# A change to a kernel

A Trainium2 kernel in Tile. Each change is traced through the code before it is run; then its result is given, and at the end why.

## The inputs

From the reference program:

~~~python
D_MODEL = 2048
BATCH = 1
SEQ = 256
DEPTH = 1
CHUNK = 64
Q_BLOCK = 128
ROPE_THETA = 10000.0
NORM_EPS = 1e-6
N_HEADS = 16
N_KV_HEADS = 4
HEAD_DIM = 128
ATTN_WIDTH = N_HEADS * HEAD_DIM
KV_WIDTH = N_KV_HEADS * HEAD_DIM
TOPK_MAX = 256
N_IDX_HEADS = 16
IDX_DIM = 64
SSM_EXPAND = 2
SSM_WIDTH = SSM_EXPAND * D_MODEL
SSM_HEAD_DIM = 64
SSM_HEADS = SSM_WIDTH // SSM_HEAD_DIM
SSM_GROUPS = 8
SSM_STATE = 128
CONV_WIDTH = 4
CONV_CH = SSM_WIDTH + 2 * SSM_GROUPS * SSM_STATE
D_FF = -(-8 * D_MODEL // (3 * 256)) * 256
IN_SIZES = (ATTN_WIDTH, KV_WIDTH, KV_WIDTH, N_IDX_HEADS * IDX_DIM, IDX_DIM, N_IDX_HEADS, SSM_WIDTH, CONV_CH, SSM_HEADS)
IN_COLS = sum(IN_SIZES)
kernel_name = 'hybrid_dsa_ssd_block'
_drawn_inputs = setup_inputs
def setup_inputs(seed: int = 0) -> dict:
    key = jax.random.key(seed)
    ks = jax.random.split(key, 20)
    f32 = jnp.float32
    L = DEPTH
    def nrm(k, shape, fan_in):
        return jax.random.normal(k, shape, f32) * (fan_in ** -0.5)
    def gain(k, shape):
        return 1.0 + 0.02 * jax.random.normal(k, shape, f32)
    dt0 = jnp.exp(jax.random.uniform(ks[8], (L, SSM_HEADS), f32, minval=math.log(1e-3), maxval=math.log(1e-1)))
    return {
        'x': jax.random.normal(ks[0], (BATCH, SEQ, D_MODEL), f32),
        'w_in': nrm(ks[1], (L, D_MODEL, IN_COLS), D_MODEL),
        'w_gate': nrm(ks[2], (L, D_MODEL, 2 * D_MODEL), D_MODEL),
        'w_attn_branch': nrm(ks[3], (L, ATTN_WIDTH, D_MODEL), ATTN_WIDTH),
        'w_ssm_branch': nrm(ks[4], (L, SSM_WIDTH, D_MODEL), SSM_WIDTH),
        'w_out': nrm(ks[5], (L, D_MODEL, D_MODEL), D_MODEL),
        'conv_w': nrm(ks[6], (L, CONV_WIDTH, CONV_CH), CONV_WIDTH),
        'conv_b': 0.02 * jax.random.normal(ks[7], (L, CONV_CH), f32),
        'dt_bias': dt0 + jnp.log(-jnp.expm1(-dt0)),
        'a_log': jnp.log(jax.random.uniform(ks[9], (L, SSM_HEADS), f32, minval=1.0, maxval=16.0)),
        'd_skip': 1.0 + 0.1 * jax.random.normal(ks[10], (L, SSM_HEADS), f32),
        'g_ssm_norm': gain(ks[11], (L, SSM_WIDTH)),
        'g_mix': gain(ks[12], (L, D_MODEL)),
        'g_ffn': gain(ks[13], (L, D_MODEL)),
        'w_ffn_in': nrm(ks[14], (L, D_MODEL, 2 * D_FF), D_MODEL),
        'w_ffn_out': nrm(ks[15], (L, D_FF, D_MODEL), D_FF),
        'g_final': gain(ks[16], (D_MODEL,)),
    }
def setup_inputs(seed=0):
    import zlib
    import numpy as np
    out = dict(_drawn_inputs(seed))
    spreads = {}
    factors = {'conv_b': 3.793, 'g_ssm_norm': 5.338, 'g_ffn': 4.174, 'g_final': 2.904}
    for name, (base, spread) in spreads.items():
        noise = np.random.default_rng([zlib.crc32(name.encode()), seed]).standard_normal(out[name].shape)
        drawn = base * np.exp(spread * noise) if base else spread * noise
        out[name] = __import__('jax').numpy.asarray(drawn.astype(out[name].dtype))
    for name, factor in factors.items():
        out[name] = (out[name] * factor).astype(out[name].dtype)
    return out
~~~

## The kernel

This version passes the check below. Parts that the changes do not touch are left out, as marked.

~~~python
import math
from contextlib import ExitStack, nullcontext
import concourse.bass as bass
import concourse.tile as tile
from concourse import mybir
from concourse._compat import with_exitstack
F32 = mybir.dt.float32
F32R = mybir.dt.float32r
AF = mybir.ActivationFunctionType
ALU = mybir.AluOpType
AX = mybir.AxisListType
P = 128
S = 256
T = S // P
D = 2048
KT = D // P
HD = 128
NH = 16
NKV = 4
NIDX = 16
IDX = 64
TOPK = 64
W_SSM = 4096
GROUPS = 8
SH = 64
HPG = SH // GROUPS
DFF = 5632
NPAIR = DFF // 512
EPS = 1e-6
NEG_VIS = -3.0e38
NEG_SEL = -3.4028e38
NEG_BIAS = -1.0e30
PAIR_GROUPS = ((0, 4, (1, 1, 1, 0)), (4, 8, (1, 1, 1, 0)), (8, 11, None))
QUADS = (1, 1, 1, 0)
MIXES = (
    ((0, 0, 0, 0), ()),
    ((1, 1, 0, 0), ((2, 0), (2, 1), (0, 0), (1, 0), (0, 1), (1, 1), (3, 0), (3, 1))),
    ((1, 1, 1, 0), ((3, 0), (3, 1), (0, 0), (1, 0), (2, 0), (0, 1), (1, 1), (2, 1))),
    ((1, 1, 1, 0), ((3, 0), (3, 1), (0, 1), (0, 0), (1, 0), (2, 0), (1, 1), (2, 1))),
)
START = 4
THREE = (10,)
FOUR = (16,)
NHL = 5
AHEAD = 60
PLAIN = 2
def mix_of(block):
    return MIXES[0 if block < PLAIN else 2 if block in THREE else 3 if block in FOUR else 1]
BANK, FREES, LATER = range(3)
C_GM = 0
C_CW = 16
C_CB = 208
C_GF = 256
C_GS = 272
C_DS = 304
C_N = 336
K_ID = 0
K_TRI = 128
K_T = 256
K_CA = 256
K_SA = 384
K_CI = 512
K_SI = 576
K_V0 = 640
K_V1 = 768
K_N = 1024
@with_exitstack
def hybrid_block(ctx, tc, xt, x, consts, cols, heads, gfin, w_a, w_i, w_m, w_g, w_ab, w_sb, w_o, w_f1, w_f2, out):
    nc = tc.nc
    cp = ctx.enter_context(tc.tile_pool(name="cp", bufs=1))
    wraw = ctx.enter_context(tc.tile_pool(name="wraw", bufs=3))
    whi = ctx.enter_context(tc.tile_pool(name="whi", bufs=NHL))
    wlo = ctx.enter_context(tc.tile_pool(name="wlo", bufs=NHL))
    big = ctx.enter_context(tc.tile_pool(name="big", bufs=11))
    mid = ctx.enter_context(tc.tile_pool(name="mid", bufs=8))
    ev = ctx.enter_context(tc.tile_pool(name="ev", bufs=4))
    sm = ctx.enter_context(tc.tile_pool(name="sm", bufs=2))
    smx_ctx = ctx.enter_context(ExitStack())
    smx = smx_ctx.enter_context(tc.tile_pool(name="smx", bufs=2))
    dp = ctx.enter_context(tc.tile_pool(name="dp", bufs=1, space=bass.MemoryType.DRAM))
    uop = smx_ctx.enter_context(tc.tile_pool(name="uop", bufs=1))
    pctx = ctx.enter_context(ExitStack())
    mm = pctx.enter_context(tc.tile_pool(name="mm", bufs=4, space=bass.MemoryType.PSUM))
    trp = pctx.enter_context(tc.tile_pool(name="trp", bufs=4, space=bass.MemoryType.PSUM))
    uid = [0]
    def nm(s):
        uid[0] += 1
        return f"{s}_{uid[0]}"
    def big_t(shape, dt=F32, name="b"):
        return big.tile(shape, dt, tag="s8", name=nm(name))
    def mid_t(shape, dt=F32, name="m"):
        return mid.tile(shape, dt, tag="s4", name=nm(name))
    def ev_t(shape, name):
        return ev.tile(shape, F32, tag="ev", name=nm(name))
    def tr_t(shape, name="tr"):
        return trp.tile(shape, F32, tag="tr", name=nm(name))
    def sd_t(shape, name="sd"):
        return trp.tile(shape, F32, tag="tr", name=nm(name))
    PRE = 3000
    hi_ops = []
    xt_sb = [big_t([P, 8, S], name="xt") for _ in range(2)]
    def load_xt(k0, k1):
        i = k0 // 8
        nc.sync.dma_start(xt_sb[i][:, k0 % 8 : k0 % 8 + k1 - k0, :], xt[:, k0:k1, :])
    kc = cp.tile([P, K_T], F32, name="kc")
    tabs = mid_t([P, K_N - K_T], name="tabs")
    colp = cp.tile([P, C_N], F32, name="colp")
    headp = cp.tile([SH, 2], F32, name="headp")
    ident = kc[:, K_ID : K_ID + P]
    tri = kc[:, K_TRI : K_TRI + P]
    neg_half = cp.tile([P, T], F32, name="neg_half")
    nc.gpsimd.memset(neg_half, -0.5)
    nc.scalar.activation(cp.tile([P, T], F32, name="early"), neg_half, AF.Copy)
    def ccol(base, i):
        return colp[:, base + i : base + i + 1]
    def rstd_of(ssq, n, name, eng=nc.gpsimd):
        w = ssq.shape[1]
        v = sm.tile([P, w], F32, tag="rv", name=nm("rv"))
        eng.tensor_scalar(v, ssq, 1.0 / n, EPS, ALU.mult, ALU.add)
        r = sm.tile([P, w], F32, tag=name, name=nm(name))
        nc.gpsimd.tensor_tensor(r, v, neg_half[:, :w], ALU.pow)
        q = sm.tile([P, w], F32, tag="rq", name=nm("rq"))
# ... lines 123 to 131 left out
    def hl_tiles():
        return whi.tile([P, 1024], F32R, tag="hi", name=nm("hi")), wlo.tile([P, 1024], F32R, tag="lo", name=nm("lo"))
    def gemm(w, first, N, nk, lhs, before=None, late=0):
        ps = [mm.tile([P, 512], F32, tag="mm", name=nm("mm")) if before is None else tr_t([P, 512], "mm") for _ in range(T)]
        held = []
        def one(t, kt, rh, rl):
            lh, ll = lhs(kt, t)
            o = ps[t][:, :N]
            nc.tensor.matmul(o, lh, rh, start=(kt == 0), stop=False)
            nc.tensor.matmul(o, lh, rl, start=False, stop=False)
            nc.tensor.matmul(o, ll, rh, start=False, stop=(kt == nk - 1))
        kt = 0
        for c in range(nk // 4):
            if before is not None:
                before(c)
            with tc.high_priority(PRE):
                raw = wraw.tile([P, 4, 512], F32, tag="raw", name=nm("raw"))
                rawf = raw.rearrange("p k n -> p (k n)")
                if before is None or c > 0:
                    nc.sync.dma_start(rawf[:, : 4 * N], w[first + c])
                else:
                    for q in range(2):
                        first_load = nc.sync.dma_start(rawf[:, q * N : (q + 1) * N], w[first][:, q * N : (q + 1) * N])
            if before is not None and c == 0:
                with tc.issue_after(first_load.ins):
                    before(0, 1)
                    with tc.high_priority(PRE):
                        nc.sync.dma_start(rawf[:, 2 * N : 4 * N], w[first][:, 2 * N : 4 * N])
            for h in range(2):
                src = rawf[:, 2 * h * N : 2 * (h + 1) * N]
                with tc.high_priority(PRE):
                    if nk - late <= kt < nk - 8:
                        hi, lo = mid_t([P, 1024], F32R, name="hi"), mid_t([P, 1024], F32R, name="lo")
                    else:
                        hi, lo = hl_tiles()
                    step = N if before is not None and kt == 0 else 2 * N
                    for q in range(0, 2 * N, step):
                        o = slice(q, q + step)
                        hi_ops.append(nc.scalar.activation(hi[:, o], src[:, o], AF.Copy))
                        nc.vector.tensor_tensor(lo[:, o], src[:, o], hi[:, o].bitcast(F32), ALU.subtract)
                for k in range(2):
                    rh = hi[:, k * N : (k + 1) * N]
                    rl = lo[:, k * N : (k + 1) * N]
                    for t in range(T):
                        if t > 0 and kt >= nk - late:
                            held.append((t, kt, rh, rl))
                        else:
                            one(t, kt, rh, rl)
                    kt += 1
        for a in held:
            one(*a)
        return ps
    def split(dst_hi, dst_lo, src, g=None):
        if g is None:
            nc.scalar.activation(dst_hi, src, AF.Copy)
            nc.vector.tensor_tensor(dst_lo, src, dst_hi.bitcast(F32), ALU.subtract)
        else:
            nc.scalar.activation(dst_hi, src, AF.Copy, scale=g)
            nc.vector.scalar_tensor_tensor(dst_lo, src, g, dst_hi.bitcast(F32), ALU.mult, ALU.subtract)
    def trans_split(src, dst_hi, dst_lo, gbase=None):
        for h in range(2):
            tp = tr_t([P, 2, S])
            for c in range(2):
                for t in range(T):
                    o = (2 * h + c) * P
                    nc.tensor.transpose(tp[:, c, t * P : (t + 1) * P], src(t, o), ident)
            if gbase is None:
                split(dst_hi[:, 2 * h : 2 * h + 2, :], dst_lo[:, 2 * h : 2 * h + 2, :], tp)
            else:
                for c in range(2):
                    k = 2 * h + c
                    split(dst_hi[:, k, :], dst_lo[:, k, :], tp[:, c, :], colp[:, gbase + k : gbase + k + 1])
    ua = [big_t([P, 2, 8, P], F32R, name="ua") for _ in range(4)]
    def xt_of(k):
        return xt_sb[k // 8][:, k % 8, :]
# ... lines 207 to 219 left out
    def lhs_u(k, t):
        q, j = divmod(k, 4)
        return ua[q][:, 0, 2 * j + t, :], ua[q][:, 1, 2 * j + t, :]
    def lhs_of(hi, lo):
        def f(k, t):
            i, j = divmod(k, 8)
            return hi[i][:, j, t * P : (t + 1) * P], lo[i][:, j, t * P : (t + 1) * P]
        return f
    def lhs_quads(tiles):
        def f(k, t):
            a = tiles[k // 4]
            return a[:, 0, k % 4, t * P : (t + 1) * P], a[:, 1, k % 4, t * P : (t + 1) * P]
        return f
    wzf = smx.tile([P, 512], F32, tag="rtmp", name="wz")[:, :256]
# ... lines 234 to 244 left out
    onec = cp.tile([P, 1], F32, name="onec")
    nc.gpsimd.memset(onec, 1.0)
    rstd = cp.tile([P, T], F32, name="rstd")
    def rs(t):
        return rstd[:, t : t + 1]
    rope = smx.tile([P, 384], F32, tag="rope", bufs=1, name="rope")
    def rope_apply(dst, src, t, nh, half):
# ... lines 252 to 254 left out
        tmp = smx.tile([P, 512], F32, tag="rtmp", name=nm("rtmp"))
# ... lines 256 to 265 left out
        nc.vector.tensor_tensor(tv[:, :, 1, :], sv[:, :, 0, :], sb_, ALU.mult)
        nc.vector.tensor_tensor(dv[:, :, 0, :], dv[:, :, 0, :], tv[:, :, 0, :], ALU.subtract)
        nc.vector.tensor_tensor(dv[:, :, 1, :], dv[:, :, 1, :], tv[:, :, 1, :], ALU.add)
    widx = smx.tile([P, T, NIDX], F32, tag="widx", bufs=1, name="widx")
    dcols = cp.tile([P, 4, SH], F32, name="dcols")
    acum_d = dp.tile([SH, 384], F32, name="acum_d")
    kbd_h = mid_t([P, 2, S], F32R, name="kbdh")
    kbd_l = mid_t([P, 2, S], F32R, name="kbdl")
    isc = [cp.tile([P, P * (t + 1)], F32, name=f"isc{t}") for t in range(T)]
    inits = [tabs[:, K_V0 - K_T : K_V0 - K_T + P], tabs[:, K_V1 - K_T : K_V1 - K_T + S]]
    seen = [False] * T
    def operand_sums(f):
        sub = lambda o, a, b: nc.vector.tensor_tensor(o, a, b, ALU.subtract)
        nc.vector.tensor_tensor(f[:, 4, :], f[:, 1, :], f[:, 3, :], ALU.add)
        sub(f[:, 5, :], f[:, 4, :], f[:, 0, :])
        sub(f[:, 6, :], f[:, 2, :], f[:, 5, :])
        sub(f[:, 7, :], f[:, 0, :], f[:, 1, :])
    us = uop.tile([P, 2, 2, 3, P], F32R, name="us")
    us = [us[:, 0], us[:, 1]]
    uf = []
    for q in range(2):
        f = big_t([P, 8, P], name="uf")
        uf.append(f)
        for k in range(2):
            o = f[:, 2 * k : 2 * k + 2, :].rearrange("p t n -> p (t n)")
            nc.scalar.activation(o, xt_of(4 * q + k), AF.Copy, scale=ccol(C_GM, 4 * q + k))
        operand_sums(f)
        split(us[q][:, 0], us[q][:, 1], f[:, 4:7, :])
    manual = ctx.enter_context(ExitStack())
    manual.enter_context(tc.manual_schedule(engines={mybir.EngineType.PE, mybir.EngineType.Activation}))
    clock, events, count = [0], [], [0]
    sevens, closing = [False], [False]
    def plan_step(job, n):
        n, kind = n if isinstance(n, tuple) else (n, BANK)
        count[0] += 1
        events.append((clock[0] + n, count[0], kind, job))
    def advance(job):
        try:
            plan_step(job, next(job["steps"]))
        except StopIteration:
            job["done"] = True
    def job_of(steps):
        job = {"steps": steps, "done": False}
        advance(job)
        return job
    def finish(job, till=lambda: False):
        while not job["done"] and not till():
            events[:] = [e for e in events if e[3] is not job]
            advance(job)
    def tick(n):
        clock[0] += n
        flush()
        pump()
        fired = False
        for e in sorted(events, key=lambda e: e[:2]):
            if e[0] > clock[0] or e not in events or e[2] != FREES and sevens[0] or e[2] == BANK and (fired or closing[0]):
                continue
            events.remove(e)
            fired = fired or e[2] == BANK
            advance(e[3])
    chunks = []
    def mixed_chunks(w, first, N, mix):
        return [(w, first + 2 * q + part, N, bool(mix[0][q] and part == 0)) for q, part in mix[1]]
    for i in range(2 + GROUPS + 1 + NKV):
        chunks += [(w_m, 8 * i + c, 512, False) for c in range(8)] if i < PLAIN else mixed_chunks(w_m, 8 * i, 512, mix_of(i))
        if i == 2:
            chunks += mixed_chunks(w_i, 0, 384, MIXES[1])
        if 3 <= i <= 2 + GROUPS:
            chunks += [(w_sb, 4 * (i - 3) + c, 512, False) for c in range(4)]
    for i in range(2):
        chunks += mixed_chunks(w_g, 8 * i, 512, mix_of(15 + i))
    ready = {}
    room = [NHL]
    lows = []
    newest = [None]
    def flush():
        for f in lows:
            f()
        lows.clear()
    def feed():
        raws = []
        def load(n):
            w, i, N, _ = chunks[n]
            raw = wraw.tile([P, 4, 512], F32, tag="raw", name=nm("raw")).rearrange("p k n -> p (k n)")
            with tc.high_priority(PRE):
                nc.sync.dma_start(raw[:, : 4 * N], w[i])
            raws.append(raw)
        load(0)
        load(1)
        for n, (w, i, N, seven) in enumerate(chunks):
            raw = raws.pop(0)
            b = ready[n] = {}
            def part(src, *keys):
                w = src.shape[1]
                hi, lo = (v[:, :w] for v in hl_tiles())
                nc.scalar.activation(hi, src, AF.Copy)
                flush()
                def low():
                    newest[0] = nc.vector.tensor_tensor(lo, src, hi.bitcast(F32), ALU.subtract).ins
                lows.append(low)
                u = w // len(keys)
                for j, k in enumerate(keys):
                    b[k] = hi[:, j * u : (j + 1) * u], lo[:, j * u : (j + 1) * u]
            def ask():
                while room[0] == 0:
                    yield
                room[0] -= 1
            tile_of = lambda j, m=1: raw[:, j * N : (j + m) * N]
            if seven:
                yield from ask()
                flush()
                ta, tb = (mid_t([P, 1024], name="ts")[:, : 2 * N] for _ in range(2))
                nc.vector.tensor_tensor(ta, tile_of(2, 2), tile_of(1, 2), ALU.subtract)
                part(tile_of(0, 2), 0, 1)
                if n + 2 < len(chunks):
                    load(n + 2)
                yield from ask()
                part(ta, 4, 5)
                nc.vector.tensor_tensor(tb[:, :N], tile_of(3), ta[:, :N], ALU.subtract)
                nc.vector.tensor_tensor(tb[:, N:], tile_of(0), tb[:, :N], ALU.subtract)
                yield from ask()
                part(tb, 6, 7)
                yield from ask()
                part(tile_of(3), 3)
            else:
                for k in range(2):
                    yield from ask()
                    part(tile_of(2 * k, 2), k)
                    if k == 0 and n + 2 < len(chunks):
                        load(n + 2)
    feeder = feed()
    def pump():
        next(feeder, None)
    at = [0]
    def operand(n, key):
        if key not in ready.get(n, ()):
            pump()
        flush()
        return ready[n][key]
    def give():
        room[0] += 1
        pump()
    def products(ps, left, alloc, a, uses):
        begun = set()
        for c, b in uses:
            if c not in ps:
                ps[c] = alloc(c)
                begun.add(c)
        for x, part in ((a[0], 0), (a[0], 1), (a[1], 0)):
            for c, b in uses:
                left[c] -= 1
                nc.tensor.matmul(ps[c], x, b[part], start=c in begun, stop=left[c] == 0)
                begun.discard(c)
    def plain_chunk(ps, left, alloc, a_of, n, cuts, edge, done=None, close=False):
        steps = [(k, t) for k in range(2) for t in range(T)]
        if edge:
            steps.sort(key=lambda u: u[1])
        for k, t in steps:
            hi, lo = operand(n, k)
            products(ps, left, alloc, a_of(k, t), [((t, i), (hi[:, o : o + m], lo[:, o : o + m])) for i, (o, m) in enumerate(cuts)])
            if t == T - 1:
                give()
            if done is not None and k == 1:
                done(t)
            closing[0] = close and (k, t) >= (0, 1)
            tick(6)
        closing[0] = False
    def bank(n):
        return lambda c: mm.tile([P, 512], F32, tag="mm", name=nm("mm"))[:, :n]
    def plain(nk, N, lhs, done):
        ps = {}
        left = {(t, i): 3 * nk for t in range(T) for i in range(2)}
        for c in range(nk // 2):
            n = at[0]
            at[0] += 1
            first, last = c == 0, c == nk // 2 - 1
            plain_chunk(ps, left, bank(N), lambda k, t: lhs(2 * c + k, t), n, ((0, N), (N, N)), first or last,
                        (lambda t: done(t, ps[t, 0], ps[t, 1])) if last else None)
    last_add = [None]
    third = None
    def mixed(block=None, alloc=ev_t, N=512, scaled=False):
        mix, order = MIXES[1] if block is None else mix_of(block)
        n7 = sum(mix)
        left = {1: 3 * n7, 5: 3 * n7, 6: 3 * n7, 7: 3 * n7, (1, 1): 3 * (KT - 2 * n7)}
        left.update({c: 3 * (KT - n7) for c in ((0, 0), (0, 1), (1, 0))})
        ps, x = {}, {}
        get = lambda c: tr_t([P, 512], f"p{c}")[:, :N] if isinstance(c, int) else bank(N)(c)
        def add(o, i, v):
            last_add[0] = nc.vector.tensor_tensor(x[o], ps[i], x[v], ALU.add).ins
        def done(t):
            for i, o in enumerate(((1, 2), (3, 4))[t]):
                if i == 0 and scaled:
                    last_add[0] = nc.vector.scalar_tensor_tensor(x[o], ps[t, i], rs(t), x[o], ALU.mult, ALU.add).ins
                else:
                    add(o, (t, i), o)
        made = 0
        for j, (q, part) in enumerate(order):
            n = at[0]
            at[0] += 1
            if not (mix[q] and part == 0):
                k0 = 0 if not mix[q] and part == 0 else 4
                last = j == len(order) - 1
                if last and scaled:
                    for t in range(T):
                        nc.scalar.activation(x[2 * t + 1], x[2 * t + 1], AF.Copy, scale=rs(t))
                plain_chunk(ps, left, get, lambda k, t: op_u(q, k0 + 2 * k + t), n, ((0, N), (N, N)), j == 0 or last, done if last else None, j + 1 < len(order) and mix[order[j + 1][0]] and order[j + 1][1] == 0)
                continue
            finish(third if mix[2] else operands)
            sevens[0] = True
            made += 1
            for m, (c, l, r) in enumerate(((1, 0, 1), ((0, 0), 2, 0), (7, 1, 5), (5, 8, 4), (6, 9, 6), ((1, 0), 3, 7), ((0, 1), 12, 3))):
                products(ps, left, get, op_u(q, 13 if l == 1 and q == 2 else l), [(c, operand(n, r))])
                if m % 2 or m == 6:
                    give()
                if made == n7:
                    if c == 1:
                        xa, xb = alloc([P, T, 512], name="xa"), alloc([P, T, 512], name="xb")
                        x.update({1: xa[:, 0, :N], 3: xa[:, 1, :N], 2: xb[:, 0, :N], 4: xb[:, 1, :N]})
                        nc.scalar.activation(x[1], ps[1], AF.Copy)
                    elif c == 6:
                        add(2, 6, 1)
                        add(3, 7, 2)
                        add(4, 5, 3)
                        add(2, 5, 2)
                tick(3)
            sevens[0] = made < n7
        return (x[1], x[3]), (x[2], x[4])
    def index_pairs(tok, npair, h0):
        for pr in range(npair):
            tq = tr_t([P, S])
            for t in range(T):
                nc.tensor.transpose(tq[:, t * P : (t + 1) * P], tok[:, t, pr * P : (pr + 1) * P], ident)
            tmp = mid_t([P, 2, S], F32R, name="qtmp")
            qh, ql = tmp[:, 0, :], tmp[:, 1, :]
            nc.scalar.activation(qh, tq, AF.Copy)
            yield (3, FREES)
            nc.vector.tensor_tensor(ql, tq, qh.bitcast(F32), ALU.subtract)
            yield 15
            for t in range(T):
                n = P * (t + 1)
                dots = sd_t([P, 2, S])
                tt = slice(t * P, (t + 1) * P)
                nc.tensor.matmul(dots[:, :, :n], qh[:, tt], kbd_h[:, :, :n], start=True, stop=False)
                nc.tensor.matmul(dots[:, :, :n], qh[:, tt], kbd_l[:, :, :n], start=False, stop=False)
                nc.tensor.matmul(dots[:, :, :n], ql[:, tt], kbd_h[:, :, :n], start=False, stop=True)
                rl = smx.tile([P, 2, S], F32, tag="rtmp", name=nm("relu"))
                nc.scalar.activation(rl[:, :, :n], dots[:, :, :n], AF.Relu)
# ... lines 513 to 519 left out
    def head_steps():
        raw = big_t([P, T, 400], name="rawa")
        for t in range(T):
            nc.scalar.activation(raw[:, t, :], ps_a[t][:, :400], AF.Copy)
        yield (6, FREES)
        sq2 = sm.tile([P, T, 2], F32, tag="sq2", bufs=1, name="sq2")
        xin = [big_t([P, D], name="xin") for _ in range(T)]
        for t in range(T):
            nc.scalar.dma_start(xin[t], x[t * P : (t + 1) * P, :])
# ... lines 529 to 534 left out
        ssq = sm.tile([P, T], F32, tag="ssq", name="ssq_x")
# ... lines 536 to 542 left out
        yield (3, FREES)
        wk0 = mid_t([P, 1024], name="wk0")
        wk1 = mid_t([P, 1024], name="wk1")
        kdup = wk0[:, 0:256].rearrange("p (t n) -> p t n", t=T)
        dtok = wk0[:, 256:384].rearrange("p (t n) -> p t n", t=T)
# ... lines 548 to 559 left out
        tp = tr_t([P, S])
# ... lines 561 to 593 left out
        tp = tr_t([P, S])
# ... lines 595 to 604 left out
        tp = tr_t([P, 4, SH])
# ... lines 606 to 608 left out
    def operand_steps():
        for q, f in enumerate(uf):
            nc.scalar.activation(ua[q][:, 0, 1, :], f[:, 7, :], AF.Copy)
        yield (6, FREES)
        for q, f in enumerate(uf):
            nc.vector.tensor_tensor(ua[q][:, 1, 1, :], f[:, 7, :], ua[q][:, 0, 1, :].bitcast(F32), ALU.subtract)
    def third_steps():
# ... lines 616 to 629 left out
        yield (6, LATER)
    def op_u(q, i):
        if i < 8:
            return ua[q][:, 0, i, :], ua[q][:, 1, i, :]
        j = {8: 0, 9: 1, 12: 2, 13: 3}[i]
        return us[q][:, 0, j, :], us[q][:, 1, j, :]
    def index_steps(v):
# ... lines 637 to 646 left out
        for t in range(T):
            for r in range(TOPK // 8):
                m8 = sm.tile([P, 8], F32, tag="m8", name=nm("m8"))
# ... lines 650 to 654 left out
    for _ in range(3):
# ... lines 656 to 679 left out
    def convs(v, cb, dst):
        for n in range(2):
            yield 6
            yield from conv_steps(v[n], cb + n, dst[:, 4 * n : 4 * n + 4, :])
    bT = big_t([P, 8, S], name="bT")
    cT = big_t([P, 8, S], name="cT")
    def plain_u():
        xa, xb = ev_t([P, T, 512], name="xa"), ev_t([P, T, 512], name="xb")
        def done(t, *banks):
            for v, p in zip((xa, xb), banks):
                nc.scalar.activation(v[:, t, :], p, AF.Copy, scale=rs(t))
        plain(KT, 512, lhs_u, done)
        return (xa[:, 0, :], xa[:, 1, :]), (xb[:, 0, :], xb[:, 1, :])
    conv_b = job_of(convs(plain_u(), 8, bT))
    v = plain_u()
    operands = job_of(operand_steps())
    finish(conv_b)
    conv_c = job_of(convs(v, 10, cT))
    def paced(v):
        return nc.gpsimd.tensor_copy(sm.tile([P, 1], F32, tag="pace", bufs=1, name=nm("pace")), v[:, 0:1]).ins
    first_e = paced(v[0][0])
    first_x = []
    acc_d = dp.tile([S, D], F32, name="acc_d")
    def decay_steps(g, Es):
        for q in range(2):
            E = big_t([P, 4, 384], name="E")
# ... lines 706 to 715 left out
        cbm = smx.tile([P, 384], F32, tag="cbm", bufs=1, name=nm("cbm"))
# ... lines 717 to 732 left out
    def decay(g):
        Es = []
        decays[g] = Es, job_of(decay_steps(g, Es))
    def ssm_steps(g, xk, z, res):
# ... lines 737 to 778 left out
        yh = mid_t([P, 4, S], F32R, name="yh")
        yl = mid_t([P, 4, S], F32R, name="yl")
# ... lines 781 to 801 left out
        part = smx.tile([P, 512], F32, tag="rtmp", name=nm("ysq"))[:, :S]
# ... lines 803 to 807 left out
        sq = sm.tile([P, T], F32, tag="ssq", name=nm("ssq"))
        nc.vector.tensor_copy(sq, sqp)
        res.append(rstd_of(sq, 512, "rsg"))
    def ssm_out(g, job, res):
        finish(job, lambda: res)
        yh, yl = res[:2]
        for nb in range(0, 4, 2):
            part = big_t([P, T, 1024], name="sums")
            def done(t, *banks):
                finish(job)
                for n, p in enumerate(banks):
                    nc.scalar.activation(part[:, t, n * 512 : (n + 1) * 512], p, AF.Copy, scale=res[2][:, t : t + 1])
                d = acc_d[t * P : (t + 1) * P, nb * 512 : (nb + 2) * 512]
                if g == 0:
                    nc.gpsimd.dma_start(d, part[:, t, :])
                else:
                    nc.gpsimd.dma_start(d, part[:, t, :], accum_op=ALU.add)
# ... lines 825 to 844 left out
    def heads_T(tok, dst):
        for h in range(2):
            tp = tr_t([P, 2, S])
            for c in range(2):
                for t in range(T):
                    o = (2 * h + c) * P
                    nc.tensor.transpose(tp[:, c, t * P : (t + 1) * P], tok[:, t, o : o + P], ident)
            nc.scalar.activation(dst[:, 2 * h : 2 * h + 2, :], tp, AF.Copy)
            yield 6
    vh = big_t([P, 2, T, 512], F32R, name="vh")
    kTt = mid_t([P, 4, S], name="kT")
    def key_steps(k, v):
        kt_ = mid_t([P, T, 512], name="ktok")
        for t in range(T):
            rope_apply(kt_[:, t, :], k[t], t, 4, 64)
            yield (6, FREES)
            nc.scalar.activation(vh[:, 0, t, :], v[t], AF.Copy, scale=rs(t))
            yield (3, FREES)
            nc.vector.scalar_tensor_tensor(vh[:, 1, t, :], v[t], rs(t), vh[:, 0, t, :].bitcast(F32), ALU.mult, ALU.subtract)
            yield (3, FREES)
        yield 6
        yield from heads_T(kt_, kTt)
# ... lines 867 to 871 left out
    acc = [big_t([P, D], name="acc") for _ in range(T)]
    ya_hi = [big_t([P, 8, S], F32R, name="yah") for _ in range(2)]
    ya_lo = [big_t([P, 8, S], F32R, name="yal") for _ in range(2)]
    def attn_steps(j, q, sg):
# ... lines 876 to 884 left out
        for t in range(T):
# ... lines 886 to 898 left out
            mx = sm.tile([P, 4], F32, tag="mx", name=nm("mx"))
            top = nc.vector.tensor_reduce(mx, sc, AX.X, ALU.max, negate=True)
            den = sm.tile([P, 4], F32, tag="den", name=nm("den"))
# ... lines 902 to 914 left out
        def spread(t, s):
            tp = tr_t([P, 512])
            for h in range(4):
                nc.tensor.transpose(tp[:, h * P : (h + 1) * P], scs[t][0][:, h, s * P : (s + 1) * P], ident)
            pT = pTs[t, s] = mid_t([P, 2, 512], F32R, name="pT")
            nc.scalar.activation(pT[:, 0, :], tp, AF.Copy)
            yield (6, FREES)
            nc.vector.tensor_tensor(pT[:, 1, :], tp, pT[:, 0, :].bitcast(F32), ALU.subtract)
        def values(t):
            av = sd_t([P, 4, P], name="av")
            avf = av.rearrange("p h q -> p (h q)")
            jd = slice(j * HD, (j + 1) * HD)
            for s in range(t + 1):
                pT = pTs[t, s]
                nc.tensor.matmul(avf, vh[:, 0, s, jd], pT[:, 0, :], start=(s == 0), stop=False)
                nc.tensor.matmul(avf, vh[:, 0, s, jd], pT[:, 1, :], start=False, stop=False)
                nc.tensor.matmul(avf, vh[:, 1, s, jd], pT[:, 0, :], start=False, stop=(s == t))
            i, o = divmod(4 * j, 8)
            yh, yl = (v[i][:, o : o + 4, t * P : (t + 1) * P] for v in (ya_hi, ya_lo))
            nc.scalar.activation(yh, av, AF.Copy)
            yield (6, FREES)
            nc.vector.tensor_tensor(yl, av, yh.bitcast(F32), ALU.subtract)
        yield from spread(0, 0)
        yield 6
        yield from spread(1, 0)
        yield 6
        yield from spread(1, 1)
        yield 6
        yield from values(0)
        yield 6
        yield from values(1)
        yield (48, LATER)
        for t in range(T):
            a = acc[t][:, j * 512 : (j + 1) * 512]
            with tc.issue_after(top.ins):
                nc.vector.tensor_tensor(a, a, sg[t], ALU.mult)
    def load_acc(j):
        c = slice(j * 512, (j + 1) * 512)
        for t in range(T):
            nc.gpsimd.dma_start(acc[t][:, c], acc_d[t * P : (t + 1) * P, c])
    load_acc(0)
    for j in range(NKV):
        v = mixed(3 + GROUPS + j)
        if j + 1 < NKV:
            with tc.issue_after(paced(v[0][0])):
                load_acc(j + 1)
        attn = job_of(attn_steps(j, *v))
    sga = []
    for nb in range(0, 4, 2):
        gate = mixed(3 + GROUPS + NKV + nb // 2, ev_t if nb == 0 else mid_t)
        if nb == 2:
            finish(attn)
        for v in gate:
            for t in range(T):
                nc.scalar.activation(v[t], v[t], AF.Sigmoid, scale=rs(t))
            sga.append(v)
    manual.close()
    smx_ctx.close()
    xtra = [ctx.enter_context(tc.tile_pool(name="xtra", bufs=1, reuse_waits="tile"))]
    lhs_ya = lhs_of(ya_hi, ya_lo)
    mT = []
    for nb in range(4):
        ps = gemm(w_ab, 4 * nb, 512, KT, lhs_ya)
        sg = sga[nb]
        for t in range(T):
            a = acc[t][:, nb * 512 : (nb + 1) * 512]
            nc.vector.tensor_tensor(sg[t], ps[t], sg[t], ALU.mult)
            nc.vector.tensor_tensor(a, a, sg[t], ALU.add)
        m = big_t([P, 2, 4, S], F32R, name="mT")
        trans_split(lambda t, c: acc[t][:, nb * 512 + c : nb * 512 + c + P], m[:, 0], m[:, 1])
        mT.append(m)
    shifted = [None]
    def quad_steps(q):
        f = big_t([P, 16, P], name="opf")
        for h in range(2):
            tp = tr_t([P, 2, S])
            for c in range(2):
                for t in range(T):
                    o = (4 * q + 2 * h + c) * P
                    nc.tensor.transpose(tp[:, c, t * P : (t + 1) * P], h_sb[t][:, o : o + P], ident)
            for c in range(2):
                k = 2 * h + c
                shifted[0] = nc.scalar.activation(
                    f[:, 2 * k : 2 * k + 2, :], tp[:, c, :].rearrange("p (t n) -> p t n", t=T), AF.Copy, scale=ccol(C_GF, 4 * q + k)
                ).ins
        yield None
        sub = lambda o, a, b: nc.vector.tensor_tensor(o, a, b, ALU.subtract)
        pairs = f[:, 0:8, :].rearrange("p (k t) n -> p k t n", t=T)
        if QUADS[q]:
            nc.vector.tensor_tensor(f[:, 8, :], f[:, 1, :], f[:, 3, :], ALU.add)
            sub(f[:, 9, :], f[:, 8, :], f[:, 0, :])
            sub(f[:, 1, :], f[:, 0, :], f[:, 1, :])
            sub(f[:, 12, :], f[:, 2, :], f[:, 9, :])
            sub(f[:, 10:12, :], pairs[:, 2:4, 0, :], pairs[:, 2:4, 1, :])
        else:
            sub(f[:, 8:12, :], pairs[:, :, 0, :], pairs[:, :, 1, :])
        a = big_t([P, 2, 8, P], F32R, name="opa")
        b = mid_t([P, 2, 4, P], F32R, name="opb")
        split(a[:, 0], a[:, 1], f[:, 0:8, :])
        split(b[:, 0], b[:, 1], f[:, 8:12, :])
        if QUADS[q]:
            split(ext[:, q, 0, :], ext[:, q, 1, :], f[:, 12, :])
        def get(i):
            if i < 8:
                return a[:, 0, i, :], a[:, 1, i, :]
            if i < 12:
                return b[:, 0, i - 8, :], b[:, 1, i - 8, :]
            return ext[:, q, 0, :], ext[:, q, 1, :]
        yield get
    def halves(raw, cuts):
        out = {}
        for i, n in cuts:
            hi, lo = (v[:, : n * 512] for v in hl_tiles())
            src = raw[:, i : i + n, :].rearrange("p k n -> p (k n)")
            nc.scalar.activation(hi, src, AF.Copy)
            low = nc.vector.tensor_tensor(lo, src, hi.bitcast(F32), ALU.subtract)
            out["low"] = low.ins
            for j in range(n):
                out[i + j] = hi[:, j * 512 : (j + 1) * 512], lo[:, j * 512 : (j + 1) * 512]
        return out
    nts = [0]
    def fetch(w, i, seven):
        with tc.high_priority(PRE):
            raw = wraw.tile([P, 4, 512], F32, tag="raw", name=nm("raw"))
            nc.sync.dma_start(raw.rearrange("p k n -> p (k n)"), w[i])
            if not seven:
                return halves(raw, ((0, 2), (2, 2)))
            b = halves(raw, ((0, 2),))
            nts[0] += 1
            ta = mid_t([P, 2, 512], name="ta")
            tb = mid_t([P, 2, 512], name="tb") if nts[0] % 2 else xtra[0].tile([P, 2, 512], F32, tag="tb", name=nm("tb"))
            nc.vector.tensor_tensor(ta, raw[:, 2:4, :], raw[:, 1:3, :], ALU.subtract)
            nc.vector.tensor_tensor(tb[:, 0, :], raw[:, 3, :], ta[:, 0, :], ALU.subtract)
            b["last"] = nc.vector.tensor_tensor(tb[:, 1, :], raw[:, 0, :], tb[:, 0, :], ALU.subtract)
            for base, t in ((6, tb), (4, ta)):
                for j, v in halves(t, ((0, 2),)).items():
# ... lines 1051 to 1053 left out
            return b
    lhs_m = lhs_quads(mT)
    h_sb = [big_t([P, D], name="h") for _ in range(T)]
    ops = []
    ext = mid_t([P, 4, 2, P], F32R, name="opx")
    sq4 = sm.tile([P, T, 4], F32, tag="sq4", name="sq4_h")
    for nb in range(4):
        xr = ev_t([P, T, 512], "xr")
        for t in range(T):
            nc.gpsimd.dma_start(xr[:, t, :], x[t * P : (t + 1) * P, nb * 512 : (nb + 1) * 512])
        ps = gemm(w_o, 4 * nb, 512, KT, lhs_m)
# ... lines 1065 to 1079 left out
    ssq2 = sm.tile([P, T], F32, tag="ssq", name="ssq_h")
    nc.vector.tensor_reduce(ssq2, sq4, AX.X, ALU.add)
    rstd2 = cp.tile([P, T], F32, name="rstd2")
    nc.vector.tensor_copy(rstd2, rstd_of(ssq2, D, "rs0"))
    pctx.close()
    mm = ctx.enter_context(tc.tile_pool(name="mmf", bufs=7, space=bass.MemoryType.PSUM, reuse_waits="tile"))
    trp = ctx.enter_context(tc.tile_pool(name="trf", bufs=1, space=bass.MemoryType.PSUM, reuse_waits="tile"))
    sq5 = sm.tile([P, T, 5], F32, tag="sq5", bufs=1, name="sq5")
    def block7(w, first, quads, get, ahead=None, after=None):
        n7 = sum(quads)
        n1 = 4 * len(quads) - 2 * n7
        left = {i: 3 * n7 for i in (1, 6, 7)}
# ... lines 1092 to 1094 left out
        ps = {}
        def prod(i, a, b):
            start = i not in ps
            if start:
                ps[i] = tr_t([P, 512], "p8") if i == 8 else mm.tile([P, 512], F32, tag="mm", name=nm(f"p{i}"))
            with tc.issue_after(after) if i == 8 and start else nullcontext():
                for j, (x, y) in enumerate(((a[0], b[0]), (a[0], b[1]), (a[1], b[0]))):
                    left[i] -= 1
                    nc.tensor.matmul(ps[i], x, y, start=start and j == 0, stop=left[i] == 0)
        order = [(q, part) for q in range(len(quads)) for part in range(2)]
# ... lines 1105 to 1132 left out
    def act_ops(src, seven, ext):
        a = big_t([P, 2, 8, P], F32R, name="act")
        f = xtra[0].tile([P, 7, P], F32, tag="f", name=nm("actf")) if seven else None
        for h in range(2):
# ... lines 1137 to 1152 left out
            else:
                split(a[:, 0, 4 * h : 4 * h + 4, :], a[:, 1, 4 * h : 4 * h + 4, :], tv)
        def get(i):
            if i < 8:
                return a[:, 0, i, :], a[:, 1, i, :]
            j = {8: 0, 9: 1, 12: 2}[i]
            for (eh, el), o, n in ext:
                if o <= j < o + n:
                    return eh[:, j - o, :], el[:, j - o, :]
        return get, a, ins.ins
    def pair(p, seven, ext):
        ps = block7(w_f1, 8 * p, QUADS, lambda q, i: ops[q](i), ahead if p == 0 else None)
# ... lines 1165 to 1167 left out
        add = lambda o, i, b: nc.vector.tensor_tensor(o, ps[i], b, ALU.add)
# ... lines 1169 to 1181 left out
        return act_ops(lambda t, o: (x2, x3)[t][:, o : o + P], seven, ext)
    def down7(first, quads, gets, after):
        for b in range(2):
            ps = block7(w_f2, first + 2 * len(quads) * b, quads, lambda q, i: gets[q](i), None, after)
# ... lines 1186 to 1188 left out
            def to_h(t, n, v):
                hv = h_sb[t][:, (2 * b + n) * 512 : (2 * b + n + 1) * 512]
                nc.vector.tensor_tensor(hv, hv, v, ALU.add)
# ... lines 1192 to 1206 left out
    for p0, p1, quads in PAIR_GROUPS:
        end = p1 == NPAIR
        acts = []
        if quads is not None:
            exb = big_t([P, 2, 8, P], F32R, name="actx")
            exs = xtra[0].tile([P, 2, 1, P], F32R, tag="ax", name=nm("actx"))
# ... lines 1213 to 1229 left out
        def lhs_a(k, t):
            return acts[k // 4][0](2 * (k % 4) + t)
        for nb in range(4):
# ... lines 1233 to 1244 left out
    for t in range(T):
        ssq3 = sm.tile([P, 1], F32, tag="ssq3", name=nm("ssq3"))
        nc.vector.tensor_reduce(ssq3, sq5[:, t, :], AX.X, ALU.add)
        r3 = rstd_of(ssq3, D, "rs3", nc.vector)
        for nb in range(4):
            a = hg[t][:, nb * 512 : (nb + 1) * 512]
            if t == 0 or nb == 1:
                nc.scalar.activation(a, a, AF.Copy, scale=r3)
            else:
                nc.vector.tensor_scalar_mul(a, a, r3)
            (nc.sync, nc.scalar)[nb % 2].dma_start(out[t * P : (t + 1) * P, nb * 512 : (nb + 1) * 512], a)
def _layout(inp):
    import numpy as np
    def f(name):
        return np.asarray(inp[name])
    def pack(w, cols, k0=0, k1=None):
        b = w[k0:k1, cols[0] : cols[1]]
        n = cols[1] - cols[0]
        c = b.shape[0] // 512
        return b.reshape(c, 4, 128, n).transpose(0, 2, 1, 3).reshape(c, 128, 4 * n)
    x = f("x")[0]
    w_in = f("w_in")[0]
    wg, wab, wsb, wo = f("w_gate")[0], f("w_attn_branch")[0], f("w_ssm_branch")[0], f("w_out")[0]
    wf1, wf2 = f("w_ffn_in")[0], f("w_ffn_out")[0]
    a = {}
    a["xt"] = np.ascontiguousarray(x.reshape(S, KT, P).transpose(2, 1, 0))
    a["x"] = np.ascontiguousarray(x)
    tok = np.arange(S, dtype=np.float32)
# ... lines 1273 to 1285 left out
    a["consts"] = cst
    a["cols"] = np.ascontiguousarray(np.concatenate([
        f("g_mix")[0].reshape(KT, P).T, f("conv_w")[0].reshape(4 * 48, P).T, f("conv_b")[0].reshape(48, P).T,
        f("g_ffn")[0].reshape(KT, P).T, f("g_ssm_norm")[0].reshape(32, P).T,
        np.repeat(f("d_skip")[0], 64).reshape(32, P).T], axis=1))
    a["heads"] = np.ascontiguousarray(np.stack([f("dt_bias")[0], f("a_log")[0]], axis=1))
    a["gfin"] = np.ascontiguousarray(f("g_final"))
    def pack2(n0, n1):
        b = np.concatenate([n0, n1], axis=1)
        n = b.shape[1]
        return b.reshape(-1, 2, 128, n).transpose(0, 2, 1, 3).reshape(-1, 128, 2 * n)
    def blocks(w, k0=0, k1=None):
        return np.concatenate([pack2(w[k0:k1, s : s + 512], w[k0:k1, s + 512 : s + 1024]) for s in range(0, D, 1024)])
    def pack7(n0, n1, quads):
        t = []
        for q, seven in enumerate(quads):
            r = [(n0[k * 128 : (k + 1) * 128], n1[k * 128 : (k + 1) * 128]) for k in range(4 * q, 4 * q + 4)]
            t.append(np.concatenate([r[1][0], r[0][0], r[0][1], r[1][1]] if seven else [*r[0], *r[1]], axis=1))
            t.append(np.concatenate([*r[2], *r[3]], axis=1))
        return np.stack(t)
    wa = np.concatenate([w_in[:, 3840:4176], w_in[:, 14416:14480]], axis=1)
    a["w_a"] = np.ascontiguousarray(pack(wa, (0, 400)))
    a["w_i"] = pack7(w_in[:, 3072:3456], w_in[:, 3456:3840], MIXES[1][0])
    u_cols = lambda s: w_in[:, s : s + 512]
    pairs = [(u_cols(12368), u_cols(12880)), (u_cols(13392), u_cols(13904))]
    pairs += [(u_cols(8272 + 512 * g), u_cols(4176 + 512 * g)) for g in range(GROUPS)]
    pairs += [(u_cols(2048), u_cols(2560))]
    pairs += [(u_cols(512 * j), wg[:, 2048 + 512 * j : 2560 + 512 * j]) for j in range(NKV)]
    a["w_m"] = np.concatenate([pack7(*p, mix_of(i)[0]) for i, p in enumerate(pairs)])
    a["w_g"] = np.concatenate([pack7(wg[:, b : b + 512], wg[:, b + 512 : b + 1024], mix_of(15 + i)[0]) for i, b in enumerate(range(0, D, 1024))])
    a["w_ab"] = np.concatenate([pack(wab, (s, s + 512)) for s in range(0, D, 512)])
    a["w_sb"] = np.concatenate([blocks(wsb, 512 * g, 512 * (g + 1)) for g in range(GROUPS)])
    a["w_o"] = np.concatenate([pack(wo, (s, s + 512)) for s in range(0, D, 512)])
    a["w_f1"] = np.concatenate([
        pack7(wf1[:, 512 * p : 512 * (p + 1)], wf1[:, DFF + 512 * p : DFF + 512 * (p + 1)], QUADS) for p in range(NPAIR)])
    a["w_f2"] = np.concatenate([
        pack7(wf2[512 * p0 : 512 * p1, b : b + 512], wf2[512 * p0 : 512 * p1, b + 512 : b + 1024], quads)
        for p0, p1, quads in PAIR_GROUPS if quads is not None for b in range(0, D, 1024)
    ] + [pack(wf2, (s, s + 512), 512 * PAIR_GROUPS[-1][0], DFF) for s in range(0, D, 512)])
    return a
def kernel(**inputs):
    import numpy as _np
    import concourse.bacc as _bacc
    import concourse.tile as _tile
    from concourse import mybir as _mybir
    from concourse.bass_utils import run_bass_kernel_spmd as _run
    nc = _bacc.Bacc("TRN2", target_bir_lowering=False, num_devices=1, dynamic_dma_scratch_size=4096)
    arrays, args = {}, []
    for name, a in _layout(inputs).items():
        arrays[f"in_{name}_dram"] = a
        args.append(nc.dram_tensor(f"in_{name}_dram", a.shape, _mybir.dt.from_np(a.dtype), kind="ExternalInput").ap())
    args.append(nc.dram_tensor("out_0_dram", (S, D), _mybir.dt.float32, kind="ExternalOutput").ap())
    with _tile.TileContext(nc, schedule_with_timeline_sim=True) as tc:
        hybrid_block(tc, *args)
    r = _run(nc, [arrays], core_ids=[0])
    return _np.asarray(r.results[0]["out_0_dram"]).reshape(1, S, D)
~~~

## The check

Each version is built for the chip and then run in the instruction-level simulator with its race detector on. The run must end, and the outputs must be finite and agree with the reference within bounds. A version can fail by a data race, a semaphore race, a deadlock, NaN or inf, wrong values, a read of memory that it has not written, or a refusal by the build. The simulator fills memory that was never written with NaN and refuses most reads of bytes that still belong to an earlier tile. Tile gives a tile its slot at its first write; tiles of one tag take their slots in the order in which the code first writes them, while other ready work may be reordered; a deadlock over slots is found when the kernel is built.

## Change 1, to the kernel above

~~~diff
--- before.py
+++ after.py
@@ -38,6 +38,11 @@
     ((1, 1, 1, 0), ((3, 0), (3, 1), (0, 0), (1, 0), (2, 0), (0, 1), (1, 1), (2, 1))),
     ((1, 1, 1, 0), ((3, 0), (3, 1), (0, 1), (0, 0), (1, 0), (2, 0), (1, 1), (2, 1))),
 )
+BRANCH = (
+    ((1,1,0,0), ((2, 0), (2, 1), (0, 0), (1, 0), (0, 1), (1, 1), (3, 0), (3, 1))),
+    ((1,1,1,0), ((3, 0), (3, 1), (0, 0), (1, 0), (2, 0), (0, 1), (1, 1), (2, 1))),
+)
+PACE = (12, 6, 12, 6)
 START = 4
 THREE = (10,)
 FOUR = (16,)
@@ -334,6 +339,8 @@
             chunks += [(w_sb, 4 * (i - 3) + c, 512, False) for c in range(4)]
     for i in range(2):
         chunks += mixed_chunks(w_g, 8 * i, 512, mix_of(15 + i))
+    for i in range(2):
+        chunks += mixed_chunks(w_ab, 8 * i, 512, BRANCH[i])
     ready = {}
     room = [NHL]
     lows = []
@@ -443,8 +450,9 @@
                         (lambda t: done(t, ps[t, 0], ps[t, 1])) if last else None)
     last_add = [None]
     third = None
-    def mixed(block=None, alloc=ev_t, N=512, scaled=False):
-        mix, order = MIXES[1] if block is None else mix_of(block)
+    def mixed(block=None, alloc=ev_t, N=512, scaled=False, plan=None, op=None, sums=None):
+        mix, order = plan or (MIXES[1] if block is None else mix_of(block))
+        op = op or op_u
         n7 = sum(mix)
         left = {1: 3 * n7, 5: 3 * n7, 6: 3 * n7, 7: 3 * n7, (1, 1): 3 * (KT - 2 * n7)}
         left.update({c: 3 * (KT - n7) for c in ((0, 0), (0, 1), (1, 0))})
@@ -468,13 +476,13 @@
                 if last and scaled:
                     for t in range(T):
                         nc.scalar.activation(x[2 * t + 1], x[2 * t + 1], AF.Copy, scale=rs(t))
-                plain_chunk(ps, left, get, lambda k, t: op_u(q, k0 + 2 * k + t), n, ((0, N), (N, N)), j == 0 or last, done if last else None, j + 1 < len(order) and mix[order[j + 1][0]] and order[j + 1][1] == 0)
+                plain_chunk(ps, left, get, lambda k, t: op(q, k0 + 2 * k + t), n, ((0, N), (N, N)), j == 0 or last, done if last else None, j + 1 < len(order) and mix[order[j + 1][0]] and order[j + 1][1] == 0)
                 continue
-            finish(third if mix[2] else operands)
+            finish(sums or (third if mix[2] else operands))
             sevens[0] = True
             made += 1
             for m, (c, l, r) in enumerate(((1, 0, 1), ((0, 0), 2, 0), (7, 1, 5), (5, 8, 4), (6, 9, 6), ((1, 0), 3, 7), ((0, 1), 12, 3))):
-                products(ps, left, get, op_u(q, 13 if l == 1 and q == 2 else l), [(c, operand(n, r))])
+                products(ps, left, get, op(q, 13 if op is op_u and l == 1 and q == 2 else l), [(c, operand(n, r))])
                 if m % 2 or m == 6:
                     give()
                 if made == n7:
@@ -968,21 +976,76 @@
             for t in range(T):
                 nc.scalar.activation(v[t], v[t], AF.Sigmoid, scale=rs(t))
             sga.append(v)
+    uy = {}
+    def branch_sums(quads):
+        for q in quads:
+            f = mid_t([P, 8, P], name="yf")
+            i, o = divmod(4 * q, 8)
+            yh, yl = (v[i][:, o : o + 2, :].rearrange("p k n -> p (k n)") for v in (ya_hi, ya_lo))
+            nc.vector.tensor_tensor(f[:, 0:4, :].rearrange("p k n -> p (k n)"), yh.bitcast(F32), yl.bitcast(F32), ALU.add)
+            operand_sums(f)
+            u = mid_t([P, 2, 4, P], F32R, name="uy")
+            uy[q] = u
+            yield (3, FREES)
+            nc.scalar.activation(u[:, 0], f[:, 4:8, :], AF.Copy)
+            yield (3, FREES)
+            nc.vector.tensor_tensor(u[:, 1], f[:, 4:8, :], u[:, 0].bitcast(F32), ALU.subtract)
+            yield (3, FREES)
+    def branch_op(plan):
+        def op(q, i):
+            j = {8: 0, 9: 1, 12: 2, 1: 3}.get(i)
+            if plan[0][q] and j is not None:
+                return uy[q][:, 0, j, :], uy[q][:, 1, j, :]
+            k, t = divmod(i, T)
+            k += 4 * q
+            v = (x[k // 8][:, k % 8, t * P : (t + 1) * P] for x in (ya_hi, ya_lo))
+            return tuple(v)
+        return op
+    mT = []
+    def gated(nb, v, t):
+        sg = sga[nb]
+        a = acc[t][:, nb * 512 : (nb + 1) * 512]
+        nc.vector.tensor_tensor(sg[t], v[t], sg[t], ALU.mult)
+        nc.vector.tensor_tensor(a, a, sg[t], ALU.add)
+    def branch_out():
+        m = big_t([P, 2, 4, S], F32R, name="mT")
+        mT.append(m)
+        return m
+    def turned(nb, m, h):
+        tp = tr_t([P, 2, S])
+        for c in range(2):
+            for t in range(T):
+                o = nb * 512 + (2 * h + c) * P
+                nc.tensor.transpose(tp[:, c, t * P : (t + 1) * P], acc[t][:, o : o + P], ident)
+        nc.scalar.activation(m[:, 0, 2 * h : 2 * h + 2, :], tp, AF.Copy)
+        yield (3, FREES)
+        nc.vector.tensor_tensor(m[:, 1, 2 * h : 2 * h + 2, :], tp, m[:, 0, 2 * h : 2 * h + 2, :].bitcast(F32), ALU.subtract)
+    def branch_steps(nb, v):
+        yield PACE[2]
+        for i in range(2):
+            for t in range(T):
+                with tc.issue_after(newest[0]):
+                    gated(nb + i, v[i], t)
+                yield PACE[3]
+            m = branch_out()
+            yield PACE[0]
+            for h in range(2):
+                yield from turned(nb + i, m, h)
+                yield PACE[1]
+    for i, plan in enumerate(BRANCH):
+        sums = job_of(branch_sums([q for q in range(4) if plan[0][q] and q not in uy]))
+        v = mixed(plan=plan, op=branch_op(plan), sums=sums)
+        if i == 0:
+            turn = job_of(branch_steps(0, v))
+    finish(turn)
     manual.close()
     smx_ctx.close()
     xtra = [ctx.enter_context(tc.tile_pool(name="xtra", bufs=1, reuse_waits="tile"))]
-    lhs_ya = lhs_of(ya_hi, ya_lo)
-    mT = []
-    for nb in range(4):
-        ps = gemm(w_ab, 4 * nb, 512, KT, lhs_ya)
-        sg = sga[nb]
-        for t in range(T):
-            a = acc[t][:, nb * 512 : (nb + 1) * 512]
-            nc.vector.tensor_tensor(sg[t], ps[t], sg[t], ALU.mult)
-            nc.vector.tensor_tensor(a, a, sg[t], ALU.add)
-        m = big_t([P, 2, 4, S], F32R, name="mT")
-        trans_split(lambda t, c: acc[t][:, nb * 512 + c : nb * 512 + c + P], m[:, 0], m[:, 1])
-        mT.append(m)
+    for i in range(2):
+        for t in range(T):
+            gated(2 + i, v[i], t)
+        m = branch_out()
+        trans_split(lambda t, c: acc[t][:, (2 + i) * 512 + c : (2 + i) * 512 + c + P], m[:, 0], m[:, 1])
     shifted = [None]
     def quad_steps(q):
         f = big_t([P, 16, P], name="opf")
@@ -1313,7 +1376,7 @@
     pairs += [(u_cols(512 * j), wg[:, 2048 + 512 * j : 2560 + 512 * j]) for j in range(NKV)]
     a["w_m"] = np.concatenate([pack7(*p, mix_of(i)[0]) for i, p in enumerate(pairs)])
     a["w_g"] = np.concatenate([pack7(wg[:, b : b + 512], wg[:, b + 512 : b + 1024], mix_of(15 + i)[0]) for i, b in enumerate(range(0, D, 1024))])
-    a["w_ab"] = np.concatenate([pack(wab, (s, s + 512)) for s in range(0, D, 512)])
+    a["w_ab"] = np.concatenate([pack7(wab[:, b : b + 512], wab[:, b + 512 : b + 1024], BRANCH[i][0]) for i, b in enumerate(range(0, D, 1024))])
     a["w_sb"] = np.concatenate([blocks(wsb, 512 * g, 512 * (g + 1)) for g in range(GROUPS)])
     a["w_o"] = np.concatenate([pack(wo, (s, s + 512)) for s in range(0, D, 512)])
     a["w_f1"] = np.concatenate([
~~~

### Trace

1. Hunks in order.
   - `BRANCH` and `PACE` are constants.
   - `chunks` gains 16 `w_ab` entries.
   - `mixed` takes `plan`, `op` and `sums`.
   - A new block adds `uy`, `branch_sums`, `branch_op`, `gated`, `branch_out`, `turned`, `branch_steps` and two `mixed` calls. It touches tags s4, s8, ev, tr and mm.
   - `manual.close()` and `smx_ctx.close()` now come after that block, and the four `gemm(w_ab, ...)` calls are gone.
   - `_layout` packs `w_ab` with `pack7`.

2. Packing. Old: 4 column blocks times 4 chunks of [128, 2048], so 16. New: `pack7` stacks 8 tiles of [128, 2048] per pair of column blocks, twice, so 16 again. `mixed_chunks(w_ab, 8 * i, 512, BRANCH[i])` indexes `8i + 2q + part`, at most 15. The same `BRANCH[i][0]` decides both the seven packing and the `seven` flag, so layout and reader agree. The first seven tile holds k1n0, k0n0, k0n1, k1n1, as for the other blocks.

3. Left operands. Does `branch_op` give what `op_u` gave? For u, `f[:, 4:7]` goes to `us` as indices 8, 9, 12, and `f[:, 7]` becomes index 1. Here `u` holds `f[:, 4:8]` and the map is `{8: 0, 9: 1, 12: 2, 1: 3}`, the same sums. `f[:, 0:4]` is filled from `ya[i][:, o : o + 2, :]` flattened, giving k0t0, k0t1, k1t0, k1t1, which is the order `operand_sums` expects. Indices 0, 2, 3 fall to `divmod(i, T)`: (0,0), (1,0), (1,1). For part 1, indices 4 to 7 give k 2 and 3. In a plain quad, i = 1 has `plan[0][q]` equal to 0 and reads ya. The 13 substitution is limited to `op is op_u`, so q = 2 reads `uy[2]` slot 3. The generator's `x` has its own scope, so the DRAM `x` survives.

4. Who writes uy before it is read? `finish(sums or ...)` precedes each seven. In trip 0 the job covers q 0 and 1; in trip 1 `q not in uy` leaves only q 2. ya is complete because `finish(attn)` ran at nb = 2, before the block. That also issues the last `a * sg` of attention, so `gated` reads finished acc columns.

5. Counts for PSUM start/stop. Trip 0, n7 = 2: banks 1, 5, 6, 7 get 6 matmuls each; (1,1) gets 3·12 = 36, from 4 k in each of two plain quads plus 2 k from each seven quad's part 1, 12 k in all. (0,0), (0,1), (1,0) get 3·14: 12 plain plus one product per seven. Trip 1, n7 = 3: (1,1) gets 3·10, which is 4 + 6 k; the others 3·13, which is 10 + 3. All reach zero at the end.

6. Feed. A seven asks for room four times and gives at m = 1, 3, 5, 6; its consumed keys 1,0 / 5,4 / 6,7 / 3 follow the production order. Plain chunks ask and give twice. With NHL = 5 and in-order consumption, a key asked for while room is zero would need five unused pairs ahead of it, which cannot arise. After chunk 16 of w_ab, `next(feeder, None)` absorbs exhaustion, and the last pending low is issued by `flush()` inside `tick`.

7. Tag ev, 4 slots. Does trip 1 find two free? At its start the live tiles are the gates sga[0], sga[1] and trip 0's xa, xb: four. Run the clock from c0, where `turn` is queued at +12. Chunk (3,0) ticks at +6, 12, 18, 24: +12 issues `gated(0, ., 0)`, +18 issues `gated(0, ., 1)`, +24 reaches `branch_out`, next event +36. Chunk (3,1) ticks +30, then `closing` holds +36, 42, 48; `sevens` holds the rest until the third seven ends. So at that seven's `c == 1`, gated(1) has not been issued. Is this a deadlock? gated(0) was the last reader of sga[0] and of trip 0's xa, since `v[0]` is (x[1], x[3]), both in xa. Two slots are free for the new xa and xb; sga[1] and the old xb keep the other two. Exactly four, and every release precedes the Activation write in code order.

8. Tag s4, 8 slots. Gates 2 and 3 take two. Trip 0 adds uy0, uy1, one yf (its last read precedes the next yf), and the feed's ta, tb: 7. Trip 1 with run-ahead: sga 2, uy 3, yf 1, ta and tb 2: 8 of 8. A second ts pair cannot overlap, because `flush()` stands before the next `ta` and the earlier tb's reads are issued by then. Since this live set fits in code order and first writes keep that order, no slot waits on an instruction behind it. Attention's own s4 use is partly left out; by then `finish(attn)` has issued its readers. Run-ahead during gate 2 could allocate ta, tb a little earlier, beside attention tiles whose count is not fully shown.

9. Tag s8, 11 slots. ua's last readers are the w_g blocks and vh's are in `values`, all issued before. acc 2, ya 4 and four mT make 10. mT order: nb 0, 1 are appended by `turn`, finished by `finish(turn)`, then 2 and 3; `lhs_quads(mT)` therefore sees 0 to 3.

10. PSUM. Seven blocks hold all four tr banks (1, 5, 6, 7). Could `turned` hold one at that time? Its first half is the event at +36, held by `closing` and then `sevens`. It runs in trip 1's last three plain chunks, after the adds on banks 6, 7 and 5 and the copy of bank 1 were issued. Its FREES step then reads out the bank. Two engines on one tr bank are serialized by Tile within the tensor.

11. Engine rules. `gated` has two SBUF inputs starting at partition 0, one quadrant; `turned` has one PSUM and one SBUF input. The Trainium skill's PSUM page permits at most one PSUM tensor input for a VectorE instruction, which holds here. Matmul operands uy and ya are F32R tiles. `issue_after(newest[0])` points at an already traced vector subtraction, so its edges go forward.

12. Values. x1, x3 are column half 0 for tokens 0 and 1, x2, x4 half 1. `gated(nb + i, v[i], t)` and `gated(2 + i, v[i], t)` match `sga` by 512-column block. Attention output takes no `rs` factor, and `scaled` stays False, as in the old gemm. The sums add only fp32-level rounding over hi + lo.

13. Weighing. No hazard survives the printed lines. The riskiest new access is trip 1's write of xa and xb into full ev slots; it is closed by `gated(0, ...)` firing at +12 and +18, ahead of the `closing` ticks. The remaining doubt is s4 pressure with unseen attention tiles at the end of the gates. The forecast is a pass.

Verdict before the run: it passes the check (chance of passing: 81 in 100).

### Result

The version passed the check. It also gave the right result on a Trainium2 chip.

## Why change 1 passed

A near version deadlocked:

~~~text
DeadlockException: Deadlock detected!
Tile xa_1903_9862 (needed by I-9864, InstActivation from kernel.py::492) is waiting for a slot of tag 'ev' of pool 'ev' (bufs=4); all of that tag's slots are held by xa_1659_8682, xa_1816_9447, xb_1660_8683, xb_1817_9448.
Tile raw_1934_10076 (needed by I-10077, InstDMACopy from kernel.py::156) is waiting for a slot of tag 'raw' of pool 'wraw' (bufs=3); all of that tag's slots are held by raw_1883_9761, raw_1894_9817, raw_1929_10042.
If the tiles on a line above must be live at the same time, raise bufs= for their tag or give some of them another tag.
  line 1403, in kernel: with _tile.TileContext(nc, schedule_with_timeline_sim=True) as tc:
~~~

From that version to this one:

~~~diff
--- before.py
+++ after.py
@@ -41,5 +41,5 @@
 BRANCH = (
     ((1,1,0,0), ((2, 0), (2, 1), (0, 0), (1, 0), (0, 1), (1, 1), (3, 0), (3, 1))),
-    ((1,1,1,1), ((0, 1), (0, 0), (1, 0), (1, 1), (2, 0), (3, 0), (2, 1), (3, 1))),
+    ((1,1,1,0), ((3, 0), (3, 1), (0, 0), (1, 0), (2, 0), (0, 1), (1, 1), (2, 1))),
 )
 PACE = (12, 6, 12, 6)
@@ -1050,8 +1050,6 @@
     def quad_steps(q):
         f = big_t([P, 16, P], name="opf")
-        tps = [tr_t([P, 2, S]) for _ in range(2)]
-        if q == 3:
-            tps.reverse()
-        for h, tp in enumerate(tps):
+        for h in range(2):
+            tp = tr_t([P, 2, S])
             for c in range(2):
                 for t in range(T):
~~~

The tightest place is tag `ev`, `bufs=4`. When the second branch block starts, `sga[0]`, `sga[1]` and the first block's xa and xb fill it. The new xa is written at the third seven, at `c == 1`. So `gated(0, ...)`, last reader of `sga[0]` and the old xa, must be issued earlier.

`branch_steps` waits `PACE[2]`, 12. The order starts `(3, 0), (3, 1)`, and a plain chunk follows `(3, 0)`, so `closing` stays off. Ticks 12 and 18 issue both halves of `gated(0, ...)`. Two slots become free, for the new xa and xb.

The near version's order starts `(0, 1), (0, 0)`. Tick 6 comes too early. `close and (k, t) >= (0, 1)` blocks BANK events at 12, 18 and 24. Then `sevens[0] = made < n7` blocks every event that is not FREES until four sevens are made, yet xa is allocated inside the fourth. Its four `ev` holders fit the two gate tiles and the first block's pair. I-9864 fits `nc.scalar.activation(x[1], ps[1], AF.Copy)`. The `raw` line is likely a consequence: the feeder's copies follow on the hand-ordered Activation queue.

The waiting tile and the four holders come from the message; that a tile keeps its slot until its last reader is done is how Tile releases tiles, and the event gating comes from the code. The `quad_steps` lines of the diff touch only tag `tr`, which the message does not name. That build gave no program.

The trace in hindsight. Step 7 decided it: it counted four live `ev` tiles and found `gated(0, ., 0)` at 12 and `gated(0, ., 1)` at 18, before `closing` could hold them. The near run broke exactly that condition.

Recounted: 16 chunks, 36 and 30 matmuls for (1,1), 42 and 39 for the other plain banks, 10 tiles of `s8`, 8 of `s4`. 

Step 8 rested partly on left-out attention lines and left the pressure on `s4` open; the pass settles that this build finds slots for it. Step 10's tr order is settled in the same way for deadlock. The correct result on the chip is reported for this version only.

To carry over. When work that releases pool slots is issued by a hand-made event clock, check for each reordered or longer block that the releasing event can fire before the block's first write to a full tag, counting every gate (here `closing` and `sevens`) that holds events back.
